# A change to a kernel

A Trainium2 kernel in Tile. Each change is traced through the code before it is run; then its result is given, and at the end why.

## The inputs

From the reference program:

~~~python
D_MODEL = 1024
BATCH = 1
SEQ = 256
DEPTH = 2
N_Q_HEADS = 8
N_KV_HEADS = 2
HEAD_DIM = 128
Q_GROUP = N_Q_HEADS // N_KV_HEADS
ATTN_WIDTH = N_Q_HEADS * HEAD_DIM
KV_WIDTH = N_KV_HEADS * HEAD_DIM
ROPE_AXIS_DIM = HEAD_DIM // 2
ROPE_THETA = 10000.0
GRID_W = 64
Q_BLOCK = 128
LRU_WIDTH = D_MODEL
LRU_BLOCKS = 8
LRU_BLOCK_W = LRU_WIDTH // LRU_BLOCKS
CONV_WIDTH = 4
CONV_PAD_LEFT = 2
CONV_PAD_RIGHT = 1
LRU_C = 8.0
N_BRANCHES = 2
IN_WIDTH = ATTN_WIDTH + 2 * KV_WIDTH + 2 * LRU_WIDTH + N_BRANCHES * D_MODEL
D_FF = 2816
N_EXPERTS = 8
TOP_K = 2
EXPERT_FF = 3584
N_DENSE = (DEPTH + 1) // 2
N_MOE = DEPTH // 2
N_MOD = 6
NORM_EPS = 1e-6
kernel_name = "hybrid_rglru_gqa_axialrope_moe_encoder"
~~~

The reference program's inputs, by name, type and shape:

~~~text
x: float32 [1, 256, 1024]
c: float32 [1, 1024]
w_mod: float32 [2, 1024, 6144]
b_mod: float32 [2, 6144]
w_in: float32 [2, 1024, 5632]
q_norm_gain: float32 [2, 128]
k_norm_gain: float32 [2, 128]
conv_w: float32 [2, 4, 1024]
conv_b: float32 [2, 1024]
lru_w_a: float32 [2, 2, 8, 128, 128]
lru_b_a: float32 [2, 2, 1024]
lru_w_x: float32 [2, 2, 8, 128, 128]
lru_b_x: float32 [2, 2, 1024]
lru_lambda: float32 [2, 2, 1024]
w_o_attn: float32 [2, 1024, 1024]
w_o_lru: float32 [2, 1024, 1024]
w_out: float32 [2, 1024, 1024]
ffn_w_gate: float32 [1, 1024, 2816]
ffn_w_up: float32 [1, 1024, 2816]
ffn_w_down: float32 [1, 2816, 1024]
router_w: float32 [1, 1024, 8]
router_b: float32 [1, 8]
moe_w_gate: float32 [1, 8, 1024, 3584]
moe_w_up: float32 [1, 8, 1024, 3584]
moe_w_down: float32 [1, 8, 3584, 1024]
final_gain: float32 [1024]
~~~

## The kernel

This version passes the check below. Parts that the changes do not touch are left out, as marked.

~~~python
import contextlib
import numpy as np
import concourse.bass as bass
import concourse.tile as tile
from concourse import mybir
from concourse.bass import ds
F32 = mybir.dt.float32
F32R = mybir.dt.float32r
I32 = mybir.dt.int32
U32 = mybir.dt.uint32
AF = mybir.ActivationFunctionType
OP = mybir.AluOpType
AX = mybir.AxisListType
T = 256
D = 1024
ND = D // 128
IN_W = 5632
D_FF = 2816
NE = 8
E_FF = 3584
EPS = 1e-6
GRID_W = 64
_CW, _CB, _BA, _BX, _LAM, _BM = 0, 32, 40, 56, 72, 88
_LV = 136
_VC = 2 * _LV
_VR = _VC + 8
NV = _VR + 64
_ID, _IOTA = 0, 128
NC_ = 256
def trunk(tc, a, out, dbg=None):
    nc = tc.nc
    ctx = contextlib.ExitStack()
    cst = ctx.enter_context(tc.tile_pool(name="cst", bufs=1))
    wts = ctx.enter_context(tc.tile_pool(name="wts", bufs=1))
    act = ctx.enter_context(tc.tile_pool(name="act", bufs=1))
    psp = ctx.enter_context(tc.tile_pool(name="psp", bufs=1, space=bass.MemoryType.PSUM))
    ctx.enter_context(tc.manual_schedule())
    V, S, PE, G = nc.vector, nc.scalar, nc.tensor, nc.gpsimd
    def place3(dt):
        return wts.tile([128, 2048], dt, name="raw3", tag="raw3", bufs=1)
    raws = [place3(F32) if i == 3 else wts.tile([128, 2048], F32, name=f"raw{i}") for i in range(7)]
    wls = [wts.tile([128, 2048], F32R, name=f"wl{i}") for i in range(2)]
    SLOTS = {"rawa": raws[:3], "lru": raws[4:6], "mod": raws[5:], "mod1": raws[6:], "first": raws[1:],
             "wh": [wts.tile([128, 2048], F32R, name=f"wh{i}") for i in range(3)],
             "wl": wls}
    turn = {n: 0 for n in [*SLOTS, "wla", "raw"]}
    def slot(n):
        turn[n] += 1
        return SLOTS[n][(turn[n] - 1) % len(SLOTS[n])]
    BUFS = {"big": 7, "big2": 1, "t4k": 4, "t2k": 5, "t1k": 3, "cs": 2, "rsq": 2, "smq": 2}
    def buf(tag, shape, dt=F32, name=None):
        return act.tile(list(shape), dt, name=name or tag, tag=tag, bufs=BUFS.get(tag, 1))
    def big(name, dt=F32, shape=(128, ND, T)):
        return buf("big", shape, dt, name)
    def pm(name, shape):
        return psp.tile(shape, F32, name=name, tag="m", bufs=4)
    def pd(name, shape):
        return psp.tile(shape, F32, name=name, tag="d", bufs=4)
    def axpy(m, r, w):
        V.scalar_tensor_tensor(out=m, in0=r, scalar=w, in1=m, op0=OP.mult, op1=OP.add)
    def load(src, tag, q=None):
        r = slot(tag)
        (q or nc.sync).dma_start(out=r, in_=src)
        return r
    def split_act(hi, lo, src):
        S.copy(hi, src)
        V.tensor_tensor(out=lo, in0=src, in1=hi.bitcast(F32), op=OP.subtract)
# ... lines 68 to 71 left out
        def __init__(self, src, mm_hi, mm_lo, post=None):
            self.src, self.mm_hi, self.mm_lo, self.post = src, mm_hi, mm_lo, post
    class Run:
        def __init__(self, units, raw, wl, nxt=(), carry=((), {}, {}), engs=(V,)):
            self.units, self.tag, self.wl, self.nxt, self.engs = units, raw, wl, nxt, engs
            self.la = len(SLOTS[wl]) - 1
            self.ahead = self.la + 1 + len(SLOTS[raw])
            self.pe_at, self.ev_at = {}, {}
            self.raw, self.hi, self.lo = list(carry[0]), dict(carry[1]), dict(carry[2])
            self.i = 0
        def total(self):
            return len(self.units) + len(self.nxt)
        def carry(self):
            n = len(self.units)
            return (self.raw[n:],) + tuple({j - n: v for j, v in d.items() if j >= n} for d in (self.hi, self.lo))
        def at(self, u, pe=None, ev=None):
            if pe:
                self.pe_at.setdefault(u, []).append(pe)
            if ev:
                self.ev_at.setdefault(u, []).append(ev)
        def defer(self, pe=None, ev=None, d=1):
            self.at(self.i + d, pe, ev)
        def loads(self, upto):
            while len(self.raw) < min(upto, self.total()):
                j, n = len(self.raw), len(self.units)
                self.raw.append(load(self.units[j].src if j < n else self.nxt[j - n], self.tag))
        def make_hi(self, j):
            if j < self.total() and j not in self.hi:
                self.hi[j] = slot("wh")
                S.copy(self.hi[j], self.raw[j])
        def make_lo(self, j):
            if j < self.total() and j not in self.lo:
                self.lo[j] = slot(self.wl)
                self.engs[j % len(self.engs)].tensor_tensor(out=self.lo[j], in0=self.raw[j], in1=self.hi[j].bitcast(F32), op=OP.subtract)
        def start(self):
            self.loads(len(SLOTS[self.tag]))
            for j in range(self.la + 1):
                self.make_hi(j)
            for j in range(self.la):
                self.make_lo(j)
        def go(self, upto=None):
            upto = len(self.units) if upto is None else upto
            while self.i < upto:
                i = self.i
# ... lines 116 to 118 left out
                if u.pre:
                    u.pre()
                self.make_hi(i + self.la)
                if self.la < 2:
                    self.make_hi(i + self.la + 1)
                self.make_lo(i + self.la)
                self.loads(i + self.ahead)
                u.mm_hi(self.hi[i])
                if not u.keep:
                    self.make_hi(i + self.la + 1)
                for f in self.pe_at.pop(i, []):
                    f()
                u.mm_lo(self.lo[i])
                if not u.mm_last:
                    self.make_hi(i + self.la + 1)
                for f in self.ev_at.pop(i, []):
                    f()
# ... lines 136 to 138 left out
    vec = cst.tile([128, NV], F32, name="vec")
    nc.sync.dma_start(out=vec, in_=a["vecs"])
    xT = cst.tile([128, ND, T], F32, name="xT")
    con = cst.tile([128, NC_], F32, name="con")
    ones = cst.tile([128, 128], F32, name="ones")
    V.memset(ones, 1.0)
    eps = cst.tile([128, 1], F32, name="eps")
# ... lines 146 to 148 left out
    cact = cst.tile([128, 8], F32, name="cact")
    modc = [cst.tile([128, 48], F32, name=f"modc{l}") for l in range(2)]
    g2row = cst.tile([128, D], F32, name="g2row")
    class Mod:
        def __init__(self, l, i, row=False, bank=pd):
            self.l, self.i, self.row, self.bank = l, i, row, bank
            self.r = [None, None]
        def load1(self, hv, q=None, tag="mod"):
            self.r[hv] = load(a["w_mod"][self.l, self.i, hv], tag, q)
        def acc(self, k):
            r = self.r[k // 4][:, (k % 4) * 512:(k % 4 + 1) * 512]
            if k == 0:
                self.m = buf("macc", [128, 512])
                G.tensor_tensor(out=self.m, in0=r, in1=cact[:, 0:1].to_broadcast([128, 512]), op=OP.mult)
            elif k < 4:
                G.tensor_tensor(out=r, in0=r, in1=cact[:, k:k + 1].to_broadcast([128, 512]), op=OP.mult)
                G.tensor_tensor(out=self.m, in0=self.m, in1=r, op=OP.add)
            else:
                axpy(self.m, r, cact[:, k:k + 1])
        def half0(self):
            r = [self.r[0][:, k * 512:(k + 1) * 512] for k in range(4)]
            self.m = buf("t4k", [128, 512], name="macc1")
            V.tensor_scalar(self.m, r[0], cact[:, 0:1], None, op0=OP.mult)
            axpy(self.m, r[1], cact[:, 1:2])
            for k in (2, 3):
                S.activation(r[k], r[k], AF.Identity, scale=cact[:, k:k + 1])
            G.tensor_tensor(out=r[2], in0=r[2], in1=r[3], op=OP.add)
        def half1(self):
            V.tensor_tensor(out=self.m, in0=self.m, in1=self.r[0][:, 1024:1536], op=OP.add)
            r = [self.r[1][:, k * 512:(k + 1) * 512] for k in range(4)]
            S.activation(r[3], r[3], AF.Identity, scale=cact[:, 7:8])
            for k in range(3):
                axpy(self.m, r[k], cact[:, 4 + k:5 + k])
            V.tensor_tensor(out=self.m, in0=self.m, in1=r[3], op=OP.add)
        def sums(self):
            if self.row:
                self.p = self.bank("modrow", [128, 512])
                PE.matmul(self.p, ones, self.m, start=True, stop=True)
                return
            self.p = self.bank("modp", [128, 4])
            for j in range(4):
                PE.matmul(self.p[:, j:j + 1], self.m[:, j * 128:(j + 1) * 128], ones[:, 0:1], start=True, stop=True)
        def done(self):
            l, i, p = self.l, self.i, self.p
            if self.row:
                h = (i - 10) * 512
                V.tensor_tensor(out=g2row[:, h:h + 512], in0=p, in1=g2row[:, h:h + 512], op=OP.add)
                return
            c = modc[l][:, 4 * i:4 * i + 4]
            b = vec[:, l * _LV + _BM + 4 * i:l * _LV + _BM + 4 * i + 4]
            part = i // 2
            V.scalar_tensor_tensor(out=c, in0=p, scalar=1.0 if part in (1, 4) else 0.0, in1=b, op0=OP.add, op1=OP.add)
            if part == 2:
                V.tensor_scalar(c, c, 0.5, None, op0=OP.mult)
    def mod_task(run, u0, m, n, tag="mod", late=0):
        run.at(u0 - 1, ev=lambda: m.load1(0, G, tag))
        run.at(u0 - 1 + (n // 2 if tag == "mod1" else 0), ev=lambda: m.load1(1, G, tag))
        for k in range(8):
            run.at(u0 if k < 4 else u0 + n - 1, ev=lambda k=k: m.acc(k))
        run.at(u0 + n + late, pe=m.sums, ev=m.done)
    def modcol(l, part, f):
        return modc[l][:, part * 8 + f:part * 8 + f + 1]
    def rsqrt(y, x, scale, eng=V, tag="rq"):
        n = x.shape[1]
        m = buf(tag + "m", [128, 8])[:, 0:n]
        u = buf(tag + "u", [128, 8])[:, 0:n]
        V.tensor_scalar(m, x, scale, EPS, op0=OP.mult, op1=OP.add)
        yi = y.bitcast(I32)
        V.tensor_scalar(yi, m.bitcast(I32), 1, None, op0=OP.logical_shift_right)
        V.tensor_scalar(yi, yi, -1.0, float(0x5f3759df), op0=OP.mult, op1=OP.add)
        for _ in range(3):
            eng.tensor_tensor(out=u, in0=y, in1=y, op=OP.mult)
            if eng is V:
                V.scalar_tensor_tensor(out=u, in0=u, scalar=-0.5, in1=m, op0=OP.mult, op1=OP.mult)
                V.scalar_tensor_tensor(out=y, in0=u, scalar=1.5, in1=y, op0=OP.add, op1=OP.mult)
            else:
                eng.tensor_tensor(out=u, in0=u, in1=m, op=OP.mult)
                eng.tensor_scalar(u, u, -0.5, 1.5, op0=OP.mult, op1=OP.add)
                eng.tensor_tensor(out=y, in0=y, in1=u, op=OP.mult)
    class Norm:
        def __init__(self, bank=pd, rw=None):
            self.p, self.bank, self.rw = None, bank, rw
        def square(self, f):
            sq = buf("t1k", [128, T], name="sq")
            S.activation(sq, xT[:, f, :], AF.Square)
            return sq
        def sums(self, f, sq, n=ND):
            if self.p is None:
                self.p = self.bank("ssq", [128, 9, 2])
            kw = dict(stop=(f == n - 1), skip_group_check=True)
            for t in range(2):
                PE.matmul(self.p[:, 8, t:t + 1], sq[:, t * 128:(t + 1) * 128], ones[:, 0:1],
                          start=(f == 0 and t == 0), **kw)
                if self.rw:
                    PE.matmul(self.p[:, 0:8, t], xT[:, f, t * 128:(t + 1) * 128], self.rw()[:, f, :], start=False, **kw)
        def table(self):
            d = buf("sqt", [128, 1])
            S.activation(d, eps, AF.Sqrt)
        def root(self):
            p = self.p[:, 8, :]
            self.rs = y = buf("rs", [128, 2])
            m, u = buf("rqm", [128, 2]), buf("rqu", [128, 2])
            S.activation(y, p, AF.Sqrt, scale=1.0 / D, bias=eps)
            V.tensor_scalar(m, p, 1.0 / D, EPS, op0=OP.mult, op1=OP.add)
            V.reciprocal(y, y)
            V.tensor_tensor(out=u, in0=y, in1=y, op=OP.mult)
            V.scalar_tensor_tensor(out=u, in0=u, scalar=-0.5, in1=m, op0=OP.mult, op1=OP.mult)
            V.scalar_tensor_tensor(out=y, in0=u, scalar=1.5, in1=y, op0=OP.add, op1=OP.mult)
        def scale(self, bank):
            self.root()
            dg = buf("t1k", [128, 2, 128], name="dg")
            V.tensor_tensor(out=dg, in0=ident[:, None, :].to_broadcast([128, 2, 128]),
                            in1=self.rs[:, :, None].to_broadcast([128, 2, 128]), op=OP.mult)
            self.rb = bank("rb", [128, T])
            PE.matmul(self.rb, ones, dg.rearrange("p t n -> p (t n)"), start=True, stop=True)
        def split(self, l, sh, sc):
            self.hh, self.hl = big("hh", F32R), big("hl", F32R)
            self.part(l, sh, sc, range(ND))()
            return self.hh, self.hl
        def part(self, l, sh, sc, fs, late=4):
            prev = []
            def low():
                f, h = prev.pop(0)
                V.scalar_tensor_tensor(out=self.hl[:, f, :], in0=h, scalar=modcol(l, sh, f),
                                       in1=self.hh[:, f, :].bitcast(F32), op0=OP.add, op1=OP.subtract)
            def lows():
                while prev:
                    low()
            for f in fs:
                h = buf("t2k", [128, T], name="h")
                V.scalar_tensor_tensor(out=h, in0=xT[:, f, :], scalar=modcol(l, sc, f), in1=self.rb,
                                       op0=OP.mult, op1=OP.mult)
                S.activation(self.hh[:, f, :], h, AF.Identity, bias=modcol(l, sh, f))
                prev.append((f, h))
                if len(prev) == late:
                    low()
            return lows
    def unit_T(src, x, use, last=False, new=False):
        st = {}
        kw = dict(skip_group_check=True)
        def part(fs, w, parts, first):
            w = w.rearrange("p (k f) -> p k f", k=ND)
            for k in range(ND):
                for f in fs:
                    for v, xv in enumerate(parts):
                        PE.matmul(st["p"][f][:, 0, :], w[:, k, f * 128:(f + 1) * 128], xv[:, k, :],
                                  start=(f == fs[0] and k == 0 and v == 0 and first), stop=(not first and k == ND - 1), **kw)
        def mm_hi(w):
            st["w"] = w
            if last:
                st["p"] = [pm("gt", [128, 1, T]), pm("gt", [128, 1, T])]
            else:
                p = pm("gt", [128, 2, T])
                st["p"] = [p[:, 0:1, :], p[:, 1:2, :]]
                st["all"] = p
            xh, xl = x()
            part((0,) if last else (0, 1), w, (xh,) if new else (xh, xl), True)
        def mm_lo(w):
            xh, xl = x()
            if last:
                part((0,), w, (xh,), False)
                use(st["p"][0], 0)
                part((1,), st["w"], (xh, xl), True)
                part((1,), w, (xh,), False)
                use(st["p"][1], 1)
                return
            part((0, 1), w, (xh,), False)
            if new:
                part((0, 1), st["w"], (xl,), False)
        un = Unit(src, mm_hi, mm_lo, None if last else lambda: use(st["all"]))
        un.keep, un.mm_last = last or new, last
        return un
    def units_tok(src, x, use):
        st = {}
        def half(hv):
            def go(w, parts, first, last):
                for kk in range(4):
                    for t in range(2):
                        for v, xv in enumerate(parts):
                            PE.matmul(st["p"][t], xv[:, 4 * hv + kk, t * 128:(t + 1) * 128], w[:, kk * 512:(kk + 1) * 512],
                                      start=(first and kk == 0 and v == 0), stop=(last and kk == 3))
            def mm_hi(w):
                if hv == 0:
                    st["p"] = [pm("gk", [128, 512]) for _ in range(2)]
                go(w, x(), hv == 0, False)
            def mm_lo(w):
                go(w, x()[:1], False, hv == 1)
            return Unit(src[hv], mm_hi, mm_lo, (lambda: use(st["p"])) if hv else None)
        return [half(0), half(1)]
    MIX = 34
    def mixer(l, nrm, run, U):
        vb = l * _LV
        M = {}
        w_T, w_tok = a["w_in_T"][l], a["w_in_tok"][l]
        units = run.units
        def h():
            return M["hh"], M["hl"]
        def tiny():
            lam = vec[:, vb + _LAM:vb + _LAM + 16]
            sp = buf("rt", [128, 6, 16], name="sp")
            ab, z, s2, q, k4, nk4 = (sp[:, j, :] for j in range(6))
            V.scalar_tensor_tensor(out=ab, in0=lam, scalar=-1.0, in1=lam, op0=OP.mult, op1=OP.max)
            S.activation(z, ab, AF.Exp, scale=-1.0)
            V.tensor_scalar(s2, z, 2.0, None, op0=OP.add)
            V.reciprocal(s2, s2)
            V.tensor_tensor(out=s2, in0=s2, in1=z, op=OP.mult)
            V.tensor_tensor(out=z, in0=s2, in1=s2, op=OP.mult)
            V.tensor_scalar(q, z, 1.0 / 17, 1.0 / 15, op0=OP.mult, op1=OP.add)
            for j in (13, 11, 9, 7, 5, 3, 1):
                V.tensor_tensor(out=q, in0=q, in1=z, op=OP.mult)
                V.tensor_scalar(q, q, 1.0 / j, None, op0=OP.add)
            V.scalar_tensor_tensor(out=q, in0=q, scalar=2.0, in1=s2, op0=OP.mult, op1=OP.mult)
            V.tensor_scalar(s2, lam, -1.0, 0.0, op0=OP.mult, op1=OP.max)
            V.tensor_tensor(out=q, in0=q, in1=s2, op=OP.add)
            V.tensor_scalar(nk4, q, -4.0, None, op0=OP.mult)
            V.tensor_scalar(q, q, 2.0, None, op0=OP.mult)
            bh = buf("bh", [128, 32])
            V.tensor_scalar(bh, vec[:, vb + _BA:vb + _BA + 32], 0.5, None, op0=OP.mult)
            M["nk4"], M["k2"], M["bh"] = nk4, q, bh
        def tables():
            cs = buf("t2k", [128, 2, 256], name="cs")
            gn = buf("t1k", [128, 2, 128], name="gn")
            nc.sync.dma_start(out=cs, in_=a["cossin"])
# ... lines 372 to 399 left out
        def lru(hf, u_load, u_gate, u_scan):
            n0 = 4 * hf
            K = {}
            def fetch():
                K["w"] = load(a["lru_w"][l, hf], "lru").rearrange("p (g e n j) -> p g e n j", g=2, e=2, n=4)
            def gate_pe(e, j):
                def go():
                    p = K["p", e, j] = pd("gate", [128, 2, T])
                    for g in range(2):
                        PE.matmul(p[:, g, :], K["w"][:, g, e, j, :], M["xc"][:, n0 + j, :], start=True, stop=True)
                return go
# ... lines 411 to 428 left out
            def root():
                for e in range(2):
                    tr, ti, la = K[e]
                    S.activation(tr, tr, AF.Sqrt)
                    V.scalar_tensor_tensor(out=tr, in0=la, scalar=1.0, in1=tr, op0=OP.add, op1=OP.mult)
            def scan(e):
                def go():
# ... lines 436 to 439 left out
                    V.scalar_tensor_tensor(out=ti, in0=tr, scalar=0.5, in1=ti, op0=OP.mult, op1=OP.mult)
                    edge = 0 if e == 0 else T - 1
                    V.memset(la[:, :, edge:edge + 1], 0.0)
                    af, uf = la.rearrange("p n t -> p (n t)"), ti.rearrange("p n t -> p (n t)")
                    if e == 0:
                        V.tensor_tensor_scan(out=hs.rearrange("p n t -> p (n t)"), data0=af, data1=uf,
                                             initial=0.0, op0=OP.mult, op1=OP.add)
                    else:
                        V.tensor_tensor_scan(out=tr.rearrange("p n t -> p (n t)")[:, ::-1], data0=af[:, ::-1],
                                             data1=uf[:, ::-1], initial=0.0, op0=OP.mult, op1=OP.add)
# ... lines 450 to 458 left out
        def rope(p, n, g, t, ss):
            sq = buf("t2k", [128, n, 128], name="qsq")
            o = buf("t2k", [128, n, 128], name="qr")
            u = buf("t2k", [128, n, 128], name="qu")
            ts = slice(t * 128, (t + 1) * 128)
            tab = M["tab"]
            p3 = p.rearrange("p (n i) -> p n i", n=n)
            S.activation(sq, p3, AF.Square)
            p5 = p.rearrange("p (n x s i) -> p n x s i", n=n, x=2, s=2)
            u5 = u.rearrange("p n (x s i) -> p n x s i", x=2, s=2)
# ... lines 469 to 473 left out
            G.tensor_tensor(out=o, in0=o, in1=u, op=OP.add)
            V.tensor_reduce(out=ss, in_=sq, axis=AX.X, op=OP.add)
            return o
        def use_kv(p):
# ... lines 478 to 482 left out
            for t in range(2):
                os.append(rope(p[t][:, 0:256], 2, 1, t, sm[:, 2 * t:2 * t + 2]))
                S.copy(M["vt"][:, t, :], p[t][:, 256:512])
            rk = buf("rsk", [128, 4])
# ... lines 487 to 489 left out
            def pe():
                M["kp"] = pd("kTp", [128, 2, T])
                for t in range(2):
                    for g in range(2):
                        PE.transpose(M["kp"][:, g, t * 128:(t + 1) * 128], os[t][:, g, :], ident)
            run.defer(pe, lambda: S.copy(M["kT"], M["kp"]), d=2)
        def use_q(c):
            def use(p):
                if c == 0:
                    M["qT"] = big("qT")
                sq = buf("smq", [128, 2, 4])
                def one(t):
                    o = rope(p[t], 4, 0, t, sq[:, t, :])
                    P = {}
                    def pe():
                        P["p"] = pd("qTp", [128, 4, 128])
                        for j in range(4):
                            PE.transpose(P["p"][:, j, :], o[:, j, :], ident)
                    def ev():
                        S.copy(M["qT"][:, 4 * c:4 * c + 4, t * 128:(t + 1) * 128], P["p"])
                        if t == 1:
                            r = M["rq", c] = buf("rsq", [128, 8])
                            rsqrt(r, sq.rearrange("p t h -> p (t h)"), 1.0 / 128, G, "rp")
                            G.tensor_scalar(r, r, 128.0 ** -0.5, None, op0=OP.mult)
                    run.defer(pe, ev, d=2)
# ... lines 515 to 517 left out
        def heads(h0, u):
            g, c = h0 // 4, h0 // 4
            H = {}
            hs = (0, 1)
            def scores():
                for n in hs:
                    H["s", n] = pd("score", [128, 2, T])
                    for t in range(2):
                        PE.matmul(H["s", n][:, t, :], M["qT"][:, h0 + n, t * 128:(t + 1) * 128], M["kT"][:, g, :],
                                  start=True, stop=True)
            def softmax():
                sc = buf("sc", [128, 3, 2, 2])
                rq = M["rq", c].rearrange("p (t h) -> p t h", t=2)[:, :, h0 % 4:h0 % 4 + 2]
                for n in hs:
                    V.tensor_reduce(out=sc[:, 0, :, n], in_=H["s", n], axis=AX.X, op=OP.max)
                V.scalar_tensor_tensor(out=sc[:, 1], in0=sc[:, 0], scalar=-1.0, in1=rq, op0=OP.mult, op1=OP.mult)
                for n in hs:
                    pr = H["p", n] = buf("t2k", [128, 2, T], name="pr")
                    for t in range(2):
                        S.activation(pr[:, t, :], H["s", n][:, t, :], AF.Exp, scale=rq[:, t, n:n + 1],
                                     bias=sc[:, 1, t, n:n + 1], accum_out=sc[:, 2, t, n:n + 1])
                V.reciprocal(sc[:, 2], sc[:, 2])
                for t in range(2):
                    V.tensor_scalar(H["p", 0][:, t, :], H["p", 0][:, t, :], sc[:, 2, t, 0:1], None, op0=OP.mult)
                p = H["p", 1]
                G.tensor_tensor(out=p, in0=p, in1=sc[:, 2, :, 1:2].to_broadcast([128, 2, T]), op=OP.mult)
            def turn_pe():
                for n in hs:
                    H["t", n] = pm("prT", [128, 2, T])
                    for t in range(2):
                        for k in range(2):
                            PE.transpose(H["t", n][:, k, t * 128:(t + 1) * 128],
                                         H["p", n][:, t, k * 128:(k + 1) * 128], ident)
            def turn_ev():
                for n in hs:
                    H["pT", n] = buf("t2k", [128, 2, T], name="pT")
                    S.copy(H["pT", n], H["t", n])
            def values_pe():
                H["y"] = pd("yat", [128, 2, T])
                for n in hs:
                    for k in range(2):
                        PE.matmul(H["y"][:, n, :], M["vt"][:, k, g * 128:(g + 1) * 128], H["pT", n][:, k, :],
                                  start=(k == 0), stop=(k == 1))
            def values_ev():
                if h0 == 0:
                    M["ah"], M["al"] = big("ah", F32R), buf("big2", [128, ND, T], F32R, "al")
                split_act(M["ah"][:, h0:h0 + 2, :], M["al"][:, h0:h0 + 2, :], H["y"])
# ... lines 565 to 567 left out
        def use_gate(n, b):
            def use(p):
                if b == 0:
                    M[n] = big(n)
                S.activation(M[n][:, 2 * b:2 * b + 2, :], p, AF.Tanh, scale=0.5)
            return use
        def use_xg(b):
            def use(p):
                if b == 0:
                    M["yh"], M["yl"] = big("yh", F32R), big("yl", F32R)
                fs = slice(2 * b, 2 * b + 2)
                ge = buf("t2k", [128, 2, T], name="ge")
                S.activation(ge, p, AF.Gelu_apprx_tanh)
                V.tensor_tensor(out=ge, in0=ge, in1=M["hs"][:, fs, :], op=OP.mult)
                split_act(M["yh"][:, fs, :], M["yl"][:, fs, :], ge)
            return use
        def use_olru(b):
            def use(p):
                g = M["gl"][:, 2 * b:2 * b + 2, :]
                V.scalar_tensor_tensor(out=g, in0=g, scalar=1.0, in1=p, op0=OP.add, op1=OP.mult)
            return use
        def use_oattn(b):
            def use(p):
                if b == 0:
                    M["mh"], M["ml"] = big("mh", F32R), big("ml", F32R)
                fs = slice(2 * b, 2 * b + 2)
                g = M["ga"][:, fs, :]
                V.scalar_tensor_tensor(out=g, in0=g, scalar=1.0, in1=p, op0=OP.add, op1=OP.mult)
                V.tensor_tensor(out=g, in0=g, in1=M["gl"][:, fs, :], op=OP.add)
                split_act(M["mh"][:, fs, :], M["ml"][:, fs, :], g)
            return use
        n2 = Norm(rw=(lambda: R["rw"]) if l else None)
        def use_out(b):
            sq = [None, None]
            def one(p, j):
                f = 2 * b + j
                V.scalar_tensor_tensor(out=xT[:, f, :], in0=p, scalar=modcol(l, 2, f),
                                       in1=xT[:, f, :], op0=OP.mult, op1=OP.add)
                sq[j] = n2.square(f)
            def pe():
                for j in range(2):
                    n2.sums(2 * b + j, sq[j])
            def use(p):
                one(p[:, 0, :], 0)
                one(p[:, 1, :], 1)
                run.defer(pe, d=0)
            def use_last(p, j):
                one(p[:, 0, :], j)
                if j:
                    pe()
            return use if b < 3 else use_last
        first = len(units)
        units += [unit_T(w_T[b], h, use_xr(b), new=(b == 0)) for b in range(4)]
# ... lines 621 to 630 left out
        def pre():
            if l:
                nrm.scale(pd)
                nrm.split(1, 0, 1)
            M["hh"], M["hl"] = nrm.hh, nrm.hl
        units[U].pre = pre
        run.at(U + 31, ev=n2.table)
        if l:
            run.at(U - 20, ev=tiny)
        else:
            n2.tiny = tiny
        run.at(U + 6, ev=tables)
# ... lines 643 to 652 left out
    FFN = 33
    def ffn(nrm, run, U):
        M = {}
        NB = D_FF // 256
        units = run.units
        n1 = Norm(pm)
        def h():
            return M["hh"], M["hl"]
        def use_gate(b):
            def use(p):
                M["g", b] = p
            return use
        def use_up(b):
            def use(p):
                sg = buf("t2k", [128, 2, T], name="sg")
                Ah, Al = (buf("t2k", [128, 2, T], F32R, "A" + v) for v in "hl")
                S.activation(sg, M["g", b], AF.Silu)
                V.tensor_tensor(out=sg, in0=sg, in1=p, op=OP.mult)
                split_act(Ah, Al, sg)
                M["A", b] = Ah, Al
            return use
        def unit_down(b):
            st = {}
            last = b == NB - 1
            def go(v, w, i, dt):
                PE.matmul(M["dac"][dt // 2][:, dt % 2, :], w[:, i * D + dt * 128:i * D + (dt + 1) * 128],
                          M["A", b][v][:, i, :], start=(v == 0 and not st.get("lo") and b == 0 and i == 0 and dt % 2 == 0),
                          stop=(last and i == 1 and bool(st.get("lo"))), skip_group_check=True)
            def mm_hi(w):
                if b == 0:
                    M["dac"] = [pd("dacc", [128, 2, T]) for _ in range(4)]
                st["w"] = w
                if not last:
                    for v in range(2):
                        for i in range(2):
                            for dt in range(ND):
                                go(v, w, i, dt)
            def mm_lo(w):
                if last:
                    for dt in range(ND):
# ... lines 693 to 699 left out
                        if dt % 2:
                            out(dt - 1)
                            out(dt)
                    for f, sq in st["sq"]:
                        n1.sums(f, sq)
                    return
                st["lo"] = True
# ... lines 707 to 709 left out
            def out(f):
                V.scalar_tensor_tensor(out=xT[:, f, :], in0=M["dac"][f // 2][:, f % 2, :], scalar=modcol(0, 5, f),
                                       in1=xT[:, f, :], op0=OP.mult, op1=OP.add)
                st["sq"] = st.get("sq", []) + [(f, n1.square(f))]
                if f > 2:
                    n1.sums(*st["sq"].pop(0))
            un = Unit(a["ffn_w_down"][b], mm_hi, mm_lo)
            un.keep = un.mm_last = last
            return un
        first = len(units)
        for b in range(NB):
            units.append(unit_T(a["ffn_w_gate"][b], h, use_gate(b), new=(b == 0)))
            units.append(unit_T(a["ffn_w_up"][b], h, use_up(b)))
            if b:
                units.append(unit_down(b - 1))
        units.append(unit_down(NB - 1))
        assert len(units) == first + FFN and first == U
        def pre():
            nrm.scale(pd)
            M["hh"], M["hl"] = nrm.split(0, 3, 4)
        units[U].pre = pre
        run.at(U + FFN - 1, pe=n1.table)
        return n1
    NF = E_FF // 512
    SRC = [[] for _ in range(NE)]
# ... lines 735 to 741 left out
    R = {}
    def router_pe():
        rw = vec[:, _VR:_VR + 64].rearrange("p (k e) -> p k e", k=ND)
        t = buf("t1k", [128, 8, 8], name="rwt")
        c = buf("rwc", [128, 8])
        V.tensor_tensor(out=t.rearrange("p e k -> p k e"), in0=rw,
                        in1=modc[1][:, 24:32][:, :, None].to_broadcast([128, 8, 8]), op=OP.mult)
        V.tensor_reduce(out=c, in_=t, axis=AX.X, op=OP.add)
        V.tensor_tensor(out=rw, in0=rw, in1=modc[1][:, 32:40][:, :, None].to_broadcast([128, 8, 8]), op=OP.mult)
        R["rw"] = rw
        R["p"] = pd("rbias", [128, 8])
        PE.matmul(R["p"], ones, c, start=True, stop=True)
    def router_ev():
        R["b"] = buf("rb", [128, 8])
        V.tensor_tensor(out=R["b"], in0=R["p"], in1=rbrow, op=OP.add)
    router = router_pe, router_ev
    def begin0():
        R["tri"] = buf("t2k", [128, 128], name="tri")
        nc.sync.dma_start(out=R["tri"], in_=a["tri"])
        R["first"].loads(3)
    def begin():
        first = R["first"]
        SLOTS["raw"][6] = place3(F32)
        SLOTS["wlm"] = [wls[0], big("wlg", F32R, (128, 2048)), wls[1]]
        turn["wlm"] = 0
        first.wl, first.engs = "wlm", (V, G)
        first.make_hi(0)
        first.loads(7)
        first.make_hi(1)
    def begin2():
        first = R["first"]
        first.make_lo(0)
        first.make_lo(1)
        first.loads(9)
    def moe(nrm):
# ... lines 777 to 779 left out
        def to_rows(t, q):
            p = pm("rows", [128, 4, 128])
            for j in range(4):
                PE.transpose(p[:, j, :], xT[:, 4 * q + j, t * 128:(t + 1) * 128], ident)
            S.copy(acc[:, t, q * 512:(q + 1) * 512], p.rearrange("p a b -> p (a b)"))
# ... lines 785 to 788 left out
        for t in range(2):
            S.activation(th[:, t, :], acc[:, t, :], AF.Identity, scale=nrm.rs[:, t:t + 1])
        first.make_hi(2)
        lg = buf("lg", [128, 2, 8])
        rt = buf("rt", [128, 2, 8, 8])
# ... lines 794 to 797 left out
        def f1(t):
            V.scalar_tensor_tensor(out=lg[:, t, :], in0=nrm.p[:, 0:8, t], scalar=nrm.rs[:, t:t + 1], in1=R["b"],
                                   op0=OP.mult, op1=OP.add)
        def f2(t):
            V.max(out=mx[:, t, :], in_=lg[:, t, :])
        def f3(t):
            V.max_index(out=ix[:, t, :], in_max=mx[:, t, :], in_values=lg[:, t, :])
        def f4(t):
            V.tensor_copy(fx[:, t, :], ix[:, t, :])
        def f5(t):
            V.tensor_scalar(sel[:, t, :], iota[:, 0:8], fx[:, t, 0:1], None, op0=OP.is_equal)
            V.tensor_scalar(m1[:, t, :], iota[:, 0:8], fx[:, t, 1:2], None, op0=OP.is_equal)
        def f6(t):
            V.tensor_tensor(out=tm[:, t, :], in0=sel[:, t, :], in1=m1[:, t, :], op=OP.add)
# ... lines 812 to 827 left out
        def weights():
            V.tensor_scalar(pw[:, :, 0:1], pw[:, :, 1:2], 1.0, None, op0=OP.add)
            V.reciprocal(pw[:, :, 0:1], pw[:, :, 0:1])
            V.tensor_tensor(out=pw[:, :, 1:2], in0=pw[:, :, 1:2], in1=pw[:, :, 0:1], op=OP.mult)
            for t in range(2):
                V.tensor_scalar(cw[:, t, :], sel[:, t, :], pw[:, t, 0:1], None, op0=OP.mult)
                V.scalar_tensor_tensor(out=cw[:, t, :], in0=m1[:, t, :], scalar=pw[:, t, 1:2], in1=cw[:, t, :],
                                       op0=OP.mult, op1=OP.add)
        def select(o, e, off):
            for t in range(2):
                V.tensor_scalar(o[:, t, :], iota, float(off), pos[:, t, e:e + 1], op0=OP.add, op1=OP.is_equal)
        def gather(oh, xg, xp, q):
            n = 128 if xg is not None else 64
            p = pm("gat", [128, 4, n])
            for j in range(4):
# ... lines 843 to 847 left out
            def ev():
                m = buf("t2k", [128, 4, 128], name="gm")[:, :, 0:n]
                for j in range(4):
                    V.tensor_scalar(m[:, j, :], p[:, j, :], modcol(1, 4, 4 * q + j), modcol(1, 3, 4 * q + j), op0=OP.mult, op1=OP.add)
                if xg is not None:
                    split_act(xg[:, 0, qs, :], xg[:, 1, qs, :], m)
                    if xp is not None:
                        for v in range(2):
                            (S.copy if v == 0 else V.tensor_copy)(xp[:, qs, 64 * v:64 * v + 64], xg[:, v, qs, 0:64].bitcast(F32))
                else:
                    split_act(xp[:, qs, 0:64], xp[:, qs, 64:128], m)
            return ev
        def back(oh, e, packed):
# ... lines 861 to 865 left out
            K = {}
            def pe():
                K["pt"] = pm("ohT", [128, 3, 128])
                for t in range(2):
                    PE.transpose(K["pt"][:, t, :], ohf[:, t, :], ident)
                for t in range(2):
                    PE.matmul(K["pt"][:, 2, 0:1], ohf[:, t, :], cw[:, t, e:e + 1], start=(t == 0), stop=(t == 1))
            def ev():
                K["ohT"] = buf("t1k", [128, 2, 128], F32R, "ohT")
                S.copy(K["ohT"], K["pt"][:, 0:2, :])
                K["cs"] = buf("cs", [128, 1])
                V.tensor_copy(K["cs"], K["pt"][:, 2, 0:1])
            return K, pe, ev
        def expert(e, blocks, ahead, carry):
            nb = len(blocks)
            Y = [[None, None] for _ in blocks]
            E = {}
            def mmb(o, x, k, packed, w, last, start, stop):
                if packed:
                    PE.matmul(o, x[:, k, :], w, start=start and not last, stop=stop and last)
                elif last:
                    PE.matmul(o, x[:, 0, k, :], w, start=False, stop=stop)
                else:
                    PE.matmul(o, x[:, 0, k, :], w, start=start, stop=False)
                    PE.matmul(o, x[:, 1, k, :], w, start=False, stop=False)
            def unit_in(s, m, hv):
                def go(w, last):
                    if hv == 0 and not last:
                        E[s, m] = [pm("egu", [128, 512]) for _ in blocks]
                    for bi, (oh, xg, packed) in enumerate(blocks):
                        for kk in range(4):
                            k = 4 * hv + kk
                            mmb(E[s, m][bi], xg, k, packed, w[:, kk * 512:(kk + 1) * 512], last, k == 0, k == ND - 1)
                return Unit(None, lambda w: go(w, False), lambda w: go(w, True),
                            (lambda: silu(s)) if m and hv else None)
            def silu(s):
                As = []
                for bi, (oh, xg, packed) in enumerate(blocks):
                    pg, pu = E[s, 0][bi], E[s, 1][bi]
                    A = buf("t2k", [128, 512], name="A")
                    if packed:
# ... lines 907 to 911 left out
                        G.tensor_tensor(out=A[0:64, :], in0=A[0:64, :], in1=gu[:, 1, :], op=OP.mult)
                    else:
                        S.activation(A, pg, AF.Silu)
                        V.tensor_tensor(out=A, in0=A, in1=pu, op=OP.mult)
                    As.append(A)
                P = {}
                def pe():
                    for bi, (oh, xg, packed) in enumerate(blocks):
                        n = 64 if packed else 128
                        P[bi] = pm("aT", [128, 4, n])
                        for j in range(4):
                            PE.transpose(P[bi][:, j, :], As[bi][0:n, j * 128:(j + 1) * 128], ident[0:n, 0:n])
                def ev():
                    out = []
                    for bi, (oh, xg, packed) in enumerate(blocks):
                        if packed:
                            Ah = buf("t4k", [128, 4, 2, 64], F32R, "Ap4")
                            split_act(Ah[:, :, 0], Ah[:, :, 1], P[bi])
                            out.append(Ah.rearrange("p j v s -> p j (v s)"))
                        else:
                            Ah = buf("t4k", [128, 2, 4, 128], F32R, "Ah4")
                            split_act(Ah[:, 0], Ah[:, 1], P[bi])
                            out.append(Ah)
                    E["A", s] = out
                run.defer(pe, ev)
            def unit_down(s, hv):
                def go(w, last):
                    for bi, (oh, xg, packed) in enumerate(blocks):
                        if s == 0 and hv == 0 and not last:
                            Y[bi] = [pd("Y", [128, 512]) for _ in range(2)]
                        for i in range(2):
                            j = 2 * hv + i
                            for c in range(2):
                                cc = slice(i * D + c * 512, i * D + (c + 1) * 512)
                                mmb(Y[bi][c], E["A", s][bi], j, packed, w[:, cc], last,
                                    s == 0 and j == 0, s == NF - 1 and j == 3)
                return Unit(None, lambda w: go(w, False), lambda w: go(w, True))
# ... lines 949 to 956 left out
            assert len(units) == len(SRC[e])
            run = Run(units, "raw", "wlm", SRC[e + 1] if e + 1 < NE else (), carry, (V, V, G))
            dpos = [8 + 6 * s for s in range(NF - 1)]
            bk = []
            def backs():
                for oh, xg, packed in blocks:
                    K, pe, ev = back(oh, e, packed)
                    bk.append(K)
                    run.defer(pe, ev)
            if ahead:
# ... lines 967 to 969 left out
                    def pe(n=n, f=f):
                        E["ga", n] = f()
# ... lines 972 to 974 left out
            for bi in range(nb):
                K = bk[bi]
                yh, yl = (buf("t4k", [128, D], F32R, "Y" + v) for v in "hl")
                for c in range(2):
                    cc = slice(c * 512, (c + 1) * 512)
                    ys = buf("t2k", [128, 512], name="Ys")
                    V.scalar_tensor_tensor(out=ys, in0=Y[bi][c], scalar=K["cs"], in1=g2row[:, cc], op0=OP.mult, op1=OP.mult)
                    split_act(yh[:, cc], yl[:, cc], ys)
# ... lines 983 to 988 left out
        def new_xg():
            return act.tile([128, 2, ND, 128], F32R, name="xg", tag="big", bufs=BUFS["big"])
# ... lines 991 to 996 left out
        weights()
        carry = (first.raw, first.hi, first.lo)
        for e in range(NE):
            xp = xpair[:, e % 2]
            ahead = None
            if e + 1 < NE:
                on, xn = ohs[:, (e + 1) % 2], new_xg()
                G.memset(on[:, 0, 0:2].bitcast(F32), 0.0)
                G.memset(xn[:, 0, 0, 0:2].bitcast(F32), 0.0)
                ahead = (lambda: select(on, e + 1, 0),
                         [lambda q=q: gather(on, xn, xpair[:, (e + 1) % 2], q) for q in range(2)])
            def more(packed):
                o2 = buf("t1k", [128, 2, 128], F32R, "oh2")
                select(o2, e, 128)
                x2 = buf("t4k", [128, ND, 128], F32R, "xp2") if packed else buf("big2", [128, 2, ND, 128], F32R, "xg2")
                for q in range(2):
                    gather(o2, None if packed else x2, x2 if packed else None, q)()
                return o2, x2, packed
            t0 = dict(turn)
            def branch(blocks):
                turn.update(t0)
                return expert(e, blocks(), ahead, carry)
            with tc.If(cnt[e] > 128) as big_e:
                with tc.If(cnt[e] > 192) as huge_e:
                    branch(lambda: [(oh, xg, False), more(False)])
                with huge_e.Else():
                    branch(lambda: [(oh, xg, False), more(True)])
            with big_e.Else():
                with tc.If(cnt[e] > 64) as mid_e:
                    branch(lambda: [(oh, xg, False)])
                with mid_e.Else():
                    left = branch(lambda: [(oh, xp, True)])
            carry = left
            if e + 1 < NE:
                xg, oh = xn, on
        fgrow = buf("t4k", [128, D], name="fgrow")
        nc.sync.dma_start(out=fgrow, in_=a["final_gain"][None, :].partition_broadcast(128))
        fs, rs = buf("fs", [128, 2]), buf("rs", [128, 2])
        for t in range(2):
            sq = buf("t4k", [128, D], name="fsq")
            S.activation(sq, acc[:, t, :], AF.Square, accum_out=fs[:, t:t + 1])
        rsqrt(rs, fs, 1.0 / D)
        for t in range(2):
            V.scalar_tensor_tensor(out=acc[:, t, :], in0=acc[:, t, :], scalar=rs[:, t:t + 1], in1=fgrow,
                                   op0=OP.mult, op1=OP.mult)
            nc.sync.dma_start(out=out[0, t * 128:(t + 1) * 128, :], in_=acc[:, t, :])
    start = [Mod(0, i) for i in range(4)]
    for hv in range(2):
        start[0].load1(hv, tag="first")
    S.activation(cact, vec[:, _VC:_VC + 8], AF.Silu)
    SLOTS["wla"] = wls + [None]
    run = Run([], "rawa", "wla")
    SLOTS["raw"] = raws[4:] + raws[:3] + [None]
    R["first"] = Run([], "raw", "wl", SRC[0])
    n1 = Norm(pm)
    n2 = mixer(0, n1, run, 0)
    MODS = ((6, 6, "mod1"), (12, 5, "mod1"), (18, 3, "mod"), (21, 3, "mod"), (25, 3, "mod"), (28, 3, "mod"))
    n3 = ffn(n2, run, MIX)
    n4 = mixer(1, n3, run, MIX + FFN)
    for n, (u, k, tag) in enumerate(MODS):
        mod_task(run, u, Mod(0, 4 + n), k, tag)
    for n, (l, i) in enumerate([(0, 10), (0, 11), (1, 0), (1, 1), (1, 2), (1, 3), (1, 4), (1, 5)]):
        mod_task(run, MIX + 1 + 4 * n - (n == 7), Mod(l, i, bank=pm), 3, late=1)
    for n, (u, k, tag) in enumerate(MODS):
        mod_task(run, MIX + FFN + u, Mod(1, 6 + n, row=(n >= 4)), k, tag)
    n1.hh, n1.hl = big("hh", F32R), big("hl", F32R)
    c0, c1, c2, c3 = (start[i] for i in (0, 2, 1, 3))
    def fetch(m):
        for hv in range(2):
            m.load1(hv, tag="first")
    fetch(c1)
    nc.sync.dma_start(out=xT, in_=a["xT"])
    nc.sync.dma_start(out=con, in_=a["consts"])
    fetch(c2)
    n2.tiny()
    c0.half0()
    c0.half1()
    c0.sums()
    fetch(c3)
    c1.half0()
    c1.half1()
    c1.sums()
    run.loads(1)
    c0.done()
    sq = big("sq")
    S.activation(sq, xT, AF.Square)
    G.tensor_tensor(out=sq[:, 0:4, :], in0=sq[:, 0:4, :], in1=sq[:, 4:8, :], op=OP.add)
    for f in range(4):
        n1.sums(f, sq[:, f, :], 4)
    c2.half0()
    c1.done()
    c2.half1()
    n1.scale(pm)
    c2.sums()
    c3.half0()
    lows = n1.part(0, 0, 1, range(4), 5)
    c3.half1()
    c3.sums()
    c2.done()
    run.make_hi(0)
    lows()
    c3.done()
    lows = n1.part(0, 0, 1, range(4, 8), 5)
    SLOTS["wla"][2] = place3(F32R)
    turn["wla"] = 0
    run.loads(3)
    run.engs = (G,)
    run.make_lo(0)
    run.engs = (V,)
    lows()
    run.start()
    nc.sync.dma_start(out=g2row, in_=a["b_mod"][1:2, 5 * D:6 * D].partition_broadcast(128))
    rbrow = cst.tile([128, 8], F32, name="rbrow")
    nc.sync.dma_start(out=rbrow, in_=a["router_b"][0:1, :].partition_broadcast(128))
    if dbg:
        run.go(MIX)
        dbg("x0a", xT)
        run.go(MIX + FFN)
        dbg("x0b", xT)
    run.go()
    if dbg:
        dbg("x1a", xT)
    moe(n4)
    ctx.close()
_PLAIN = ["b_mod", "q_norm_gain", "k_norm_gain", "router_b", "final_gain"]
def _by_cols(w):
    b = w.shape[:-2]
    w = w.reshape(b + (ND, 128, w.shape[-1] // 256, 256))
    return np.ascontiguousarray(np.moveaxis(w, -2, -4).swapaxes(-3, -2)).reshape(b + (-1, 128, 2048))
def _by_depth(w):
    b = w.shape[:-2]
    w = w.reshape(b + (2, 4, 128, w.shape[-1] // 512, 512))
    return np.ascontiguousarray(np.moveaxis(w, -2, -5).swapaxes(-3, -2)).reshape(b + (-1, 2, 128, 2048))
def _by_rows(w):
    b = w.shape[:-2]
    w = w.reshape(b + (w.shape[-2] // 256, 2, 128, D))
    return np.ascontiguousarray(w.swapaxes(-3, -2)).reshape(b + (-1, 128, 2048))
def _cols(v):
    v = np.asarray(v)
    return np.ascontiguousarray(v.reshape(-1, ND, 128).transpose(2, 0, 1).reshape(128, -1))
def _layout(inputs):
    g = {k: np.asarray(v) for k, v in inputs.items()}
    arrays = {n: np.ascontiguousarray(g[n]) for n in _PLAIN}
    arrays["w_mod"] = _by_depth(g["w_mod"])
    arrays["w_in_tok"] = _by_depth(g["w_in"][:, :, :1536])
    arrays["w_in_T"] = _by_cols(g["w_in"][:, :, 1536:])
    for n in ("w_o_attn", "w_o_lru", "w_out"):
        arrays[n] = _by_cols(g[n])
    lw = np.stack([g["lru_w_a"], g["lru_w_x"]], 1).reshape(2, 2, 2, 2, 4, 128, 128)
    arrays["lru_w"] = np.ascontiguousarray(lw.transpose(0, 3, 5, 1, 2, 4, 6)).reshape(2, 2, 128, 2048)
    for n in ("gate", "up"):
        arrays["ffn_w_" + n] = _by_cols(g["ffn_w_" + n][0])
        arrays["moe_w_" + n] = _by_depth(g["moe_w_" + n][0]).reshape(NE, -1, 128, 2048)
    arrays["ffn_w_down"] = _by_rows(g["ffn_w_down"][0])
    arrays["moe_w_down"] = _by_rows(g["moe_w_down"][0])
    parts = []
    for l in range(2):
        for n in ("conv_w", "conv_b", "lru_b_a", "lru_b_x", "lru_lambda", "b_mod"):
            parts.append(_cols(g[n][l]))
    parts.append(_cols(g["c"]))
    parts.append(np.ascontiguousarray(g["router_w"][0].reshape(ND, 128, NE).transpose(1, 0, 2).reshape(128, -1)))
    arrays["vecs"] = np.concatenate(parts, axis=1)
    arrays["xT"] = np.ascontiguousarray(g["x"][0].T.reshape(ND, 128, T).transpose(1, 0, 2))
    con = np.zeros((128, NC_), np.float32)
    i = np.arange(128)
    con[:, _ID:_ID + 128] = np.eye(128)
    arrays["tri"] = (i[:, None] < i[None, :]).astype(np.float32)
    con[:, _IOTA:_IOTA + 128] = i[None, :]
    pos = np.arange(T)
    inv = np.exp(np.float32(-np.log(10000.0)) * (np.float32(2.0) * np.arange(32, dtype=np.float32) / np.float32(64))).astype(np.float32)
    ang = np.stack([(pos // GRID_W).astype(np.float32)[:, None] * inv, (pos % GRID_W).astype(np.float32)[:, None] * inv], 1)
    cos = np.cos(ang.astype(np.float64))[:, :, None, :] * np.ones((1, 1, 2, 1))
    sin = np.sin(ang.astype(np.float64))[:, :, None, :] * np.array([-1.0, 1.0])[None, None, :, None]
    tb = np.stack([cos, sin]).reshape(2, 2, 128, 128).transpose(2, 0, 1, 3)
    arrays["cossin"] = np.ascontiguousarray(tb.astype(np.float32)).reshape(128, 2, 256)
    arrays["consts"] = con
    return arrays
def kernel(**inputs):
    import concourse.bacc as bacc
    from concourse.bass_utils import run_bass_kernel_spmd
    arrays = _layout(inputs)
    nc = bacc.Bacc("TRN2", target_bir_lowering=False, num_devices=1)
    aps = {n: nc.dram_tensor(f"in_{n}_dram", v.shape, mybir.dt.from_np(v.dtype), kind="ExternalInput").ap()
           for n, v in arrays.items()}
    out = nc.dram_tensor("out_0_dram", (1, T, D), F32, kind="ExternalOutput").ap()
    with tile.TileContext(nc) as tc:
        trunk(tc, aps, out)
    r = run_bass_kernel_spmd(nc, [{f"in_{n}_dram": v for n, v in arrays.items()}], core_ids=[0])
    return r.results[0]["out_0_dram"]
~~~

## The check

Each version is built for the chip and then run in the instruction-level simulator with its race detector on. The run must end, and the outputs must be finite and agree with the reference within bounds. A version can fail by a data race, a semaphore race, a deadlock, NaN or inf, wrong values, a read of memory that it has not written, or a refusal by the build. The simulator fills memory that was never written with NaN and refuses most reads of bytes that still belong to an earlier tile. Tile gives a tile its slot at its first write; tiles of one tag take their slots in the order in which the code first writes them, while other ready work may be reordered; a deadlock over slots is found when the kernel is built.

## Change 1, to the kernel above

~~~diff
--- before.py
+++ after.py
@@ -265,7 +265,7 @@
             self.hh, self.hl = big("hh", F32R), big("hl", F32R)
             self.part(l, sh, sc, range(ND))()
             return self.hh, self.hl
-        def part(self, l, sh, sc, fs, late=4):
+        def part(self, l, sh, sc, fs, late=4, room=None):
             prev = []
             def low():
                 f, h = prev.pop(0)
@@ -275,7 +275,7 @@
                 while prev:
                     low()
             for f in fs:
-                h = buf("t2k", [128, T], name="h")
+                h = room[:, f, :] if room is not None else buf("t2k", [128, T], name="h")
                 V.scalar_tensor_tensor(out=h, in0=xT[:, f, :], scalar=modcol(l, sc, f), in1=self.rb,
                                        op0=OP.mult, op1=OP.mult)
                 S.activation(self.hh[:, f, :], h, AF.Identity, bias=modcol(l, sh, f))
@@ -1084,26 +1084,26 @@
     for f in range(4):
         n1.sums(f, sq[:, f, :], 4)
     c2.half0()
-    c1.done()
     c2.half1()
     n1.scale(pm)
     c2.sums()
     c3.half0()
-    lows = n1.part(0, 0, 1, range(4), 5)
     c3.half1()
     c3.sums()
     c2.done()
+    lows = [n1.part(0, 0, 1, range(4), 9, sq)]
     run.make_hi(0)
-    lows()
+    c1.done()
     c3.done()
-    lows = n1.part(0, 0, 1, range(4, 8), 5)
+    lows.append(n1.part(0, 0, 1, range(4, 8), 9, sq))
     SLOTS["wla"][2] = place3(F32R)
     turn["wla"] = 0
     run.loads(3)
     run.engs = (G,)
     run.make_lo(0)
     run.engs = (V,)
-    lows()
+    for f in lows:
+        f()
     run.start()
     nc.sync.dma_start(out=g2row, in_=a["b_mod"][1:2, 5 * D:6 * D].partition_broadcast(128))
     rbrow = cst.tile([128, 8], F32, name="rbrow")
~~~

### Trace

1. Hunks, in order.
 - `part` gains `room=None`. No buffer changes at this line.
 - `h` becomes `room[:, f, :]`, shape [128, 256] F32, when a room is given. Otherwise it is still a `t2k` buffer.
 - In the prologue, `c1.done()` moves from after `c2.half0()` to after `run.make_hi(0)`. It touches a `pd` bank, `modc[0]` and `vec`.
 - The first `part` call moves behind `c2.done()`, with `late=9` and `sq` as room. The second also gets `late=9` and `sq`, and comes after `c3.done()`.
 - The two closures are kept in a list and run after `run.make_lo(0)`.

2. Who calls `part` with the default? `split` calls `self.part(l, sh, sc, range(ND))()`, so `room` is None and `late` is 4. For f=0, 3 and 7 the `h` is still a `t2k` tile. Nothing changes on that path.

3. Are the room's shape and placement legal? `sq = big("sq")` is [128, 8, 256] F32. The slice for f=0 is columns 0..255, for f=4 columns 1024..1279 and for f=7 columns 1792..2047, all inside the tile. The Vector write and the Scalar read are both in SBUF, starting at partition 0. The operands are legal.

4. Does writing `h` into `sq` destroy something still needed? Slices 0..3 are read by `n1.sums(f, sq[:, f, :], 4)` for f=0..3, and slices 4..7 by the `G.tensor_tensor` add. Both are traced before the new writes, on the same tile, so the tracked write-after-read dependency holds the Vector write until PE or Pool has finished. In addition, `self.rb` depends on `root`, which reads the sums' PSUM result. No race appears here.

5. Does `late=9` lose a low part? Each call has its own `prev`. Each reaches length 4, never 9, so no `low()` runs inside the loop. The list then holds two closures, and `for f in lows: f()` drains four entries from each before `run.start()`. The first reads slices 0..3 and `hh` 0..3, the second 4..7. All eight `hl` slices are written. The outer name `f` is rebound, but `lows` takes `f, h` from its own tuples.

6. Do the PSUM slots stand the later `c1.done()`? `modp` tiles use tag `d` with four slots: c0, c1, c2 and c3 are the first four. `ssq` and `rb` are built with `pm`, tag `m`. Holding c1's bank until after `c3.sums()` needs no fifth slot. No slot cycle follows.

7. Which columns of `modc[0]` does the first `part` read, and who wrote them?
 - The names are `c0, c1, c2, c3 = (start[i] for i in (0, 2, 1, 3))`, so c1 has i=2 and c2 has i=1.
 - `done` writes `modc[l][:, 4 * i:4 * i + 4]`: c0 writes columns 0..3, c2 writes 4..7, c1 writes 8..11, c3 writes 12..15.
 - `modcol(l, part, f)` is column `part * 8 + f`. With sh=0 and sc=1, the bias for f=0..3 is columns 0..3 and the scale is columns 8..11.

8. Order of the new text: `c0.done()`, sums, `n1.scale(pm)`, `c2.done()`, then `part(0, 0, 1, range(4), 9, sq)`, then `run.make_hi(0)`, and only then `c1.done()`. On the first trip, f=0, `scalar=modcol(l, sc, f)` reads column 8. By then only columns 0..7 have been written. The trip f=3 reads column 11, likewise unwritten.

9. Could scheduling save it? The reads precede the write in traced order, so the recorded relation is write-after-read: `c1.done()` must follow them. There is no earlier producer to wait for. `modc0` is a `cst` tile with bufs=1, and no printed line memsets it or loads it. The bytes are therefore never-written memory.

10. The second call, f=4..7, reads scale columns 12..15 after `c3.done()` and shift columns 4..7 after `c2.done()`. Both are written. The low parts read only the shift columns 0..7, also written. The fault is confined to the first four slices.

11. Would it stay hidden? `h` for f=0..3 feeds `hh`, `hl` and every projection of layer 0, so the NaN fill would spread if the read itself were allowed through. The omitted `use_*` lines do not decide this.

12. Weighing: the reuse of `sq`, the deferred lows and the PSUM hold all close. The read of `modc[0]` columns 8..11 before `c1.done()` happens on every schedule and is met in the prologue, ahead of any NaN in an output. The forecast is a read of never-written memory, with NaN as its consequence.

Verdict before the run: it reads memory that it has not written, or goes out of bounds (chance of passing: 3 in 100).

### Result

The version read memory that it had not written, or went out of bounds.

~~~text
RuntimeError: Attempt to read data for sbuf tensor modc0_90 (id: 24) accessed memory that's uninitialized
~~~

## Trying a fix

Steps 7 to 9 found it: modc0_90 is modc[0], and its uninitialized bytes are columns 8 to 11, read as scale by the first part call. c1.done() writes them, so it must precede that call; it can still stay behind c2.done().

~~~diff
--- before.py
+++ after.py
@@ -1092,7 +1092,7 @@
     c3.sums()
     c2.done()
+    c1.done()
     lows = [n1.part(0, 0, 1, range(4), 9, sq)]
     run.make_hi(0)
-    c1.done()
     c3.done()
     lows.append(n1.part(0, 0, 1, range(4, 8), 9, sq))
~~~

Columns 0 to 11 of modc[0] are now written before the first part call, and columns 12 to 15 before the second. The four modp tiles still fill exactly the four d slots, and sq, hh and hl take three of seven big slots. The remaining risk is a second fault in the reuse of sq or the deferred lows, but their reads and writes are tracked and all eight low slices are written, so a pass is likely. Chance of passing: 93 in 100.

The patched version passed the check.

The patched version passed, which confirms that writing columns 8 to 11 before the first `part` call is enough; it was not run on a chip. The patch cures the fault. It gives up only the place of `c1.done()` behind `run.make_hi(0)`; the call still comes later than in the kernel above. `sq` as room and the deferred lows passed together with it, not each alone. By the printed code, moving the first `part` call below `c1.done()` would also put the write before the read; that form was not run.

## Why change 1 failed

The rule comes from the check's text: bytes must be written before they are read. A write traced after the read is ordered behind it and cannot feed it. In the kernel before the change, `c1.done()` directly after `c2.half0()` protected this read.

On a chip (not run) the scale would be whatever bytes the SBUF held, so the code's arithmetic makes four slices of `hh` and `hl` wrong.

The trace in hindsight. Steps 7 and 8 decided it: the column map of `done`, set against the new order of the calls, and both hold. Step 9's "no printed line memsets it or loads it" left room for the omitted lines; the message closes that doubt. The patched version keeps `sq` as room, `late=9` and the list of closures, and its pass agrees with steps 3 to 5. It also still runs `c1.done()` after `c3.sums()`, which fits step 6's count of four `modp` tiles in four slots. No second fault showed.

To carry over. When calls that each fill a few columns of a shared tile are reordered around a reader, write down which columns each call fills, by its real index rather than its variable name, and compare them with the columns the reader takes at that point.
